# A change to a kernel

A Trainium2 kernel in raw Bass. Each change is traced through the code before it is run; then its result is given, and at the end why.

## The inputs

From the reference program:

~~~python
D_MODEL = 2048
BATCH = 1
SEQ = 128
DEPTH = 1
DEC_BATCH = 1
DEC_SEQ = 512
PAST_LEN = 128
GRID_W = 64
N_HEADS = 12
HEAD_DIM = 128
D_ATTN = N_HEADS * HEAD_DIM
D_SSM = 512
SSM_GROUP = 16
N_GROUPS = D_SSM // SSM_GROUP
STATE_DIM = 64
D_MIX = D_ATTN + D_SSM
D_IN = 3 * D_ATTN + D_SSM
WIN_H = 8
WIN_W = 16
Q_COL_BLOCK = 16
K_COL_BLOCK = 32
N_COL_BLOCKS = GRID_W // Q_COL_BLOCK
CTX_Q_BLOCK = 128
N_EXPERTS = 16
EXPERT_FF = 1024
CAPACITY_FACTOR = 2
EPS = 1e-6
NEG_INF = -1e30
kernel_name = "hymba_natten_s5_ec_diffusion_step"
~~~

The reference program's inputs, by name, type and shape:

~~~text
x_prompt: float32 [1, 128, 2048]
x_sample: float32 [1, 512, 2048]
cache_k: float32 [1, 1, 128, 12, 128]
cache_v: float32 [1, 1, 128, 12, 128]
state_ssm_re: float32 [1, 1, 2, 32, 64]
state_ssm_im: float32 [1, 1, 2, 32, 64]
c: float32 [1, 2048]
c_ctx: float32 [2048]
w_ada: float32 [1, 2048, 12288]
b_ada: float32 [1, 12288]
norm1_g: float32 [1, 2048]
norm2_g: float32 [1, 2048]
w_in: float32 [1, 2048, 5120]
q_norm_g: float32 [1, 128]
k_norm_g: float32 [1, 128]
rel_pos_bias: float32 [1, 12, 15, 31]
ssm_a_re: float32 [1, 2, 32, 64]
ssm_a_im: float32 [1, 2, 32, 64]
ssm_log_dt: float32 [1, 2, 32]
ssm_b_re: float32 [1, 2, 32, 64, 16]
ssm_b_im: float32 [1, 2, 32, 64, 16]
ssm_c_re: float32 [1, 2, 32, 16, 64]
ssm_c_im: float32 [1, 2, 32, 16, 64]
ssm_d: float32 [1, 512]
w_glu: float32 [1, 512, 512]
b_glu: float32 [1, 512]
w_out: float32 [1, 2048, 2048]
w_router: float32 [1, 2048, 16]
w_expert_gate: float32 [1, 16, 2048, 1024]
w_expert_up: float32 [1, 16, 2048, 1024]
w_expert_down: float32 [1, 16, 1024, 2048]
~~~

## The kernel

This version passes the check below. Parts that the changes do not touch are left out, as marked.

~~~python
from contextlib import ExitStack, contextmanager
import math
import numpy as np
import concourse.bass as bass
from concourse import mybir
F32 = mybir.dt.float32
U32 = mybir.dt.uint32
ALU = mybir.AluOpType
ACT = mybir.ActivationFunctionType
AX = mybir.AxisListType.X
P = 128
D = 2048
# ... lines 13 to 15 left out
TOK = N_CTX + N_LAT
TT = TOK // P
GRID_W = 64
ROWS = N_LAT // GRID_W
HEADS = 12
# ... lines 21 to 30 left out
SLOTS = CAP_L + CAP_C
EPS = 1e-6
NEG = -1e30
RPB_W = 31
RPB_H = 15
SPAN = 7 * RPB_W + 32 + 16
RPB_PAD = 16
BANK = 512
ADA_RING = 4
ADA_PIECES = 16
KEY_START = [0, 64, 192, 256]
VARIANT = [0, 1, 1, 2]
SSM_FIRST, SSM_EACH = 4, 6
BIAS_OFF = [16, 8, 0]
START = 12
RING_SLOTS = 7
LATE_PAIRS = 8
LATE_STEP = 12
LATE_HEADS = LATE_STEP * HEADS
LATE_LAST = LATE_HEADS // 16
# ... lines 51 to 56 stand in the diff
BATCH = 8
FAR = 8
BY_VECTOR, BY_SCALAR, BY_POOL = range(0, 32), range(32, CAP_L), range(CAP_L, SLOTS)
INDEX_BOUND = "the table's entries are masked to the range of the columns"
class Chain:
    def __init__(self, eng, sem):
        self.eng, self.sem, self.base, self.k = eng, sem, 0, 0
    def mark(self, ins):
        ins.then_inc(self.sem, 1)
        self.k += 1
    def wait(self):
        self.eng.wait_ge(self.sem, self.base + self.k)
    def link(self, ins):
        self.mark(ins)
        self.wait()
    @contextmanager
    def body(self, i, per):
        start, self.base, self.k = self.base + self.k, self.base + self.k + i * per, 0
        yield
        assert self.k == per, (self.k, per)
        self.base, self.k = start, 0
    def passed(self, n):
        self.base = self.base + n
def trunk_step(nc, t, out):
    ctx = ExitStack()
    with ctx:
# ... lines 83 to 85 left out
        def sem(name):
            return ctx.enter_context(nc.semaphore(name))
# ... lines 88 to 97 left out
        def bank(b, n=BANK, at=0):
            return PS[:, b * BANK + at:b * BANK + at + n]
        consts = sb("consts", [P, 352])
        ident, ones = consts[:, 0:128], consts[:, 128:256]
        masks = consts[:, 256:352].rearrange("p (v k) -> p v k", v=3)
# ... lines 103 to 122 left out
        used = [0]
        def at(start):
            used[0] = start
        def take(n, parts=P):
            a = used[0]
            used[0] += n
            assert used[0] <= 31240, used[0]
            return work[0:parts, a:a + n]
        at(0)
        X_ = take(64 * SSM_C + 16)
        X = X_[:, 0:1024].rearrange("p (g c) -> p g c", c=SSM_C)
        Xs, Y, Ys = [take(1024).rearrange("p (g c) -> p g c", c=SSM_C) for _ in range(3)]
        D9, I9 = [take(576).rearrange("p (g j) -> p g j", j=9) for _ in range(2)]
        Df, If, c8, S8, mag8, H0, mh0 = [take(64) for _ in range(7)]
        sources_end = used[0]
        w_ada_ring = [take(4096).rearrange("p (k n) -> p k n", k=8) for _ in range(ADA_RING)]
        cT_wide = take(KT * 32).rearrange("p (k m) -> p k m", m=32)
        ada_rows = [take(BANK) for _ in range(2)]
        r_are, r_aim = [take(64, 64) for _ in range(2)]
# ... lines 142 to 144 left out
        phase0_end = used[0]
        at(0)
# ... lines 147 to 154 left out
        at(sources_end)
        A2, A1 = [take(2560) for _ in range(2)]
# ... lines 157 to 163 left out
        U, Ur = [take(640).rearrange("p (i n) -> p i n", i=8) for _ in range(2)]
# ... lines 165 to 167 left out
        at(used[0] - 1024)
        u_stage = [take(BANK) for _ in range(2)]
        NW = 5
        ring_at = 31240 - 576 - NW * 1024
        assert ring_at >= used[0]
        at(ring_at)
        w_chunk = [take(1024) for _ in range(NW)]
        phase_tmp = take(576)
        W_tmp = phase_tmp.rearrange("p (i j c) -> p i j c", i=4, j=9)
        at(used[0] - 576)
        fin_rows = [take(64, 64) for _ in range(2)]
        assert ring_at >= phase0_end
        w_glu = work[:, 0:2048].rearrange("p (k n) -> p k n", k=4)
        sig_u = A2.rearrange("p (m t) -> p m t", m=4)
        vS_of = mixT_[:, TOK:13 * TOK].rearrange("p (h t n) -> p h t n", h=HEADS, t=TT)
        gT = mixT_[:, 13 * TOK:17 * TOK].rearrange("p (k t) -> p k t", k=4)
        def mix_at(k):
            return mixT_[:, (k if k < HEADS else k + 1) * TOK:(k + 1 if k < HEADS else k + 2) * TOK]
        at(0)
        late_ring = [take(BANK) for _ in range(3)]
        acc_lat = [take(BANK) for _ in range(2)]
        acc_ctx = [take(BANK) for _ in range(3)]
        prod = [take(BANK) for _ in range(2)]
        row_late = take(BANK)
        late_end = used[0]
# ... lines 193 to 199 stand in the diff
        T1, T2, T4 = [take(1024) for _ in range(3)]
        spans = take(2 * SPAN).rearrange("p (h s) -> p h s", h=2)
        kc_in = [take(128) for _ in range(2)]
        vc = [take(128) for _ in range(2)]
        kcT = [take(128) for _ in range(2)]
        assert used[0] <= ring_at
        at(ring_at)
# ... lines 207 to 213 stand in the diff
        rstd = sq[1]
        keys = take(TOK)
        heads_end = used[0]
        first_half, second_half = slice(0, HALF_T), slice(HALF_T, TOK)
        near_k, far_k = slice(0, 8), slice(8, KT)
        A11, A12 = hT[:, near_k, first_half], hT[:, far_k, first_half]
        A21, A22 = hT[:, near_k, second_half], hT[:, far_k, second_half]
        S3 = A21
        query_rms, query_scale, scaled_max = small[:, 40:45], small[:, 48:53], small[:, 56:58]
        turned_sums = sq[0][:, 0:TT * 32].rearrange("p (k i) -> p k i", k=TT)[:, :, 0]
        ctx_sums = bank(2, P, 3 * P)
        def product_bank(b):
            return bank(b, HALF_T)
        w_out_ring = [work[:, 4096 * b:4096 * b + 4096].rearrange("p (k n) -> p k n", k=8) for b in (2, 4, 5)]
        x1 = hT_[:, :].rearrange("p (t d) -> p t d", t=TT)
        at(late_end)
        gate1 = [take(1024).rearrange("p (c n) -> p c n", c=2)]
        channel_rows = take(BANK, 20)
        late_ring.append(take(BANK))
        assert used[0] <= 8192
        at(7 * 4096)
        affT = take(TOK, 16)
        assert used[0] <= 7 * 4096 + 1024
        at(7 * 4096 + 1024)
# ... lines 238 to 241 left out
        assert used[0] <= 7 * 4096 + 1536, "the context's last gated tile stands behind"
        at(7 * 4096)
        gate1.append(take(1024).rearrange("p (c n) -> p c n", c=2))
        gated = [take(512) for _ in range(2)]
# ... lines 246 to 264 left out
        def router(c, k):
            if c == 0:
                return w_r[:, k, :]
            at_, first, _ = [s for s in context_router if s[1] <= k < s[2]][0]
# ... lines 269 to 275 left out
        row_to = [take(1, SLOTS).bitcast(U32) for _ in range(2)]
        half_row = [take(1, SLOTS).bitcast(U32) for _ in range(2)]
        assert used[0] <= 31240 - 32
# ... lines 279 to 340 left out
        s_cs = sem("s_cs")
        s_Hb = sem("s_Hb")
        s_W = sem("s_W")
        s_k = sem("s_k")
        s_kev = sem("s_kev")
        s_kd = sem("s_kd")
        s_T = sem("s_T")
        s_y = sem("s_y")
        s_yev = sem("s_yev")
        s_yT = sem("s_yT")
        s_g = sem("s_g")
        s_finev = sem("s_finev")
        s_finout = sem("s_finout")
        s_wglu = sem("s_wglu")
        s_glu = sem("s_glu")
        s_sig = sem("s_sig")
        s_mixu = sem("s_mixu")
        s_vout = sem("s_vout")
        s_span = sem("s_span")
        s_padz = sem("s_padz")
# ... lines 361 to 366 stand in the diff
        s_comb = sem("s_comb")
        s_qhalf = sem("s_qhalf")
        s_ksq, KSQ = s_g, 8
        s_qss, QSS = s_xt, 4 * TT
        s_kss = sem("s_kss")
        s_qst, QST = s_xevd, 12
        s_root = sem("s_root")
        s_kn = sem("s_kn")
        s_kcT = sem("s_kcT")
        s_kcev = sem("s_kcev")
        s_knT = sem("s_knT")
        s_knev = sem("s_knev")
        s_late_mm = sem("s_late_mm")
        s_lated = sem("s_lated")
        s_prod = sem("s_prod")
        s_padd = sem("s_padd")
        s_late_row = sem("s_late_row")
        s_sc = sem("s_sc")
        s_mx = sem("s_mx")
        s_ex = sem("s_ex")
        s_pn = sem("s_pn")
        s_pT = sem("s_pT")
        s_pTev = sem("s_pTev")
        s_pv = sem("s_pv")
# ... lines 391 to 431 left out
        s_partial, PARTIAL = s_pTev, 5 * HEADS
        s_rstd, RSTD = s_kn, HEADS
        s_router, ROUTER = s_mx, 5 * HEADS
        s_columns, COLUMNS = s_pv, 5 * HEADS
# ... lines 436 to 471 left out
        def done_gate_up(e):
            return 8 if e == 0 else 12 * e + 7
        def piece_of(r):
            if r < 8:
                return 0, r
            if r >= 12 * EXPERTS - 4:
                return EXPERTS - 1, r - 12 * EXPERTS + 12
            e, j = (r - 8) // 12 + 1, ORDER[(r - 8) % 12]
            return (e if j < 8 else e - 1), j
        def token_at(slot_, v):
            return (tokens_lat if slot_ < CAP_L else tokens_ctx)[:, :, bass.ds(v, 1)]
        def rows_loaded(engine, e, first):
            _, rows = nc.values_load_multi_w_load_instructions(
                top_rows[e:e + 1, first:first + BATCH], engines=[engine], min_val=0,
                max_val=(N_LAT if first < CAP_L else N_CTX) - 1, skip_runtime_bounds_check_because=INDEX_BOUND)
            return rows
        def windows(a):
            if a == 4:
                return [(64, TT - 1, 0, P)]
            first = KEY_START[a]
# ... lines 492 to 499 stand in the diff
        def _(sp):
            for s, n in free:
                sp.sem_inc(s, n)
            sp.dma_start(consts[:, :], t["consts"]).then_inc(s_const, 16)
            for i, s_ in ((0, s_xa), (2, s_xb)):
                n = 2 if i == 0 else 3
                sp.dma_start(mixT_[:, i * D:(i + n) * D].rearrange("p (t d) -> p t d", t=n),
                             t["x"][i * P:(i + n) * P, :].rearrange("(t p) d -> p t d", p=P)).then_inc(s_, 16)
            def ada(n):
                col = BANK * (n // 4) + (D if n % 4 < 2 else 0)
                if n >= ADA_RING:
                    sp.wait_ge(s_ada_mm, n - ADA_RING + 1)
                sp.dma_start(w_ada_ring[n % ADA_RING], w_ada_v[:, 8 * (n % 2):8 * (n % 2) + 8, col:col + BANK])\
                    .then_inc(s_ada[n % ADA_RING], 16)
            def chunk_used(n):
                if n < 8:
                    sp.wait_ge(*((s_wfree, n + 1) if n < 7 else (s_v, TT)))
                else:
                    job, part = n // 4 - 2, n % 4
                    sp.wait_ge(*((s_wfree, 7 + 3 * job + part + 1) if part < 3 else (s_v, TT * (job + 2))))
# ... lines 520 to 579 left out
            def late_bias(j):
                if j:
                    sp.wait_ge(s_late_out, 32 * j)
                for i in range(2):
                    col = 2 * D + (2 * j + i) * BANK
                    sp.dma_start(row_late[64 * i:64 * i + 64], t["b_ada"][:, col:col + BANK].to_broadcast([64, BANK]))\
                        .then_inc(s_brow, 16)
            def head_spans(i, quarters=range(4)):
                if i and 0 in quarters:
                    sp.wait_ge(s_biasm, 2 * i)
                for qc in range(4 * quarters[0], 4 * quarters[-1] + 4):
                    src = bass.AP(t["rpb"].tensor, qc + 2 * i * RPB_W * RPB_H,
                                  [[RPB_W, 8], [RPB_W * RPB_H, 2], [1, SPAN]])
                    sp.dma_start(spans[qc * 8:(qc + 1) * 8, :, :], src).then_inc(s_span, 16)
            def head_cache(h):
                s = h % 2
                if h >= 2:
                    sp.wait_ge(s_kcT, h - 1)
                    sp.wait_ge(s_pv, 5 * h - 5)
                sp.dma_start(kc_in[s], t["cache_k"][:, h * P:(h + 1) * P]).then_inc(s_cache[s], 16)
                sp.dma_start(vc[s], t["cache_v"][:, h * P:(h + 1) * P]).then_inc(s_cache[s], 16)
# ... lines 601 to 612 left out
            for h in range(HEADS):
# ... lines 614 to 629 left out
                for quarter in range(4):
                    late(first + 4 + quarter)
                    if pair is not None:
# ... lines 633 to 638 left out
            def w_out(c):
                n, half = c // 2, c % 2
                if c >= 3:
                    used, used_half = (c - 3) // 2, (c - 3) % 2
                    sp.wait_ge(*((s_omm, START + 5 * (used + 1)) if used_half else (s_wdone, WDONE + used + 1)))
# ... lines 644 to 648 left out
            def gates(n):
                if n >= 2:
                    sp.wait_ge(s_x1, START + 5 * (n - 1))
                for c in range(2):
                    sp.dma_start(gate1[n % 2][:, c, :], mod_d[1 - c:2 - c, 2 * D + n * BANK:2 * D + (n + 1) * BANK]
                                 .to_broadcast([P, BANK])).then_inc(s_g1[n % 2], 16)
            def piece(e, j, r):
                dst = w_ring[r % RING]
                if j < 8:
                    n = 4 // NEAR
                    src = (w_gate_v, w_up_v)[j % 2][:, bass.ds(e, 1), n * (j // 2):n * (j // 2) + n]
                    src = src.rearrange("p e b i n -> p (e b) (i n)")
                    dst = dst.rearrange("p (b n) -> p b n", b=n)
                else:
                    src = w_down_v[:, bass.ds(e, 1), j - 8, :].rearrange("p e n -> p (e n)")
# ... lines 664 to 671 left out
            sp.wait_ge(s_biasm, HEADS)
# ... lines 673 to 676 left out
            sp.wait_ge(s_pv, 5 * HEADS)
# ... lines 678 to 712 left out
        def _(act):
# ... lines 714 to 736 left out
            for i in (3, 4):
                for b in range(4):
                    act.wait_ge(s_xt, 4 * i + b + 1)
                    act.activation(hT[:, 4 * b:4 * b + 4, i * P:(i + 1) * P], bank(b).rearrange("p (k t) -> p k t", k=4),
                                   ACT.Copy).then_inc(s_xev, 1)
# ... lines 742 to 756 left out
            def powers_out(b, to):
                act.wait_ge(s_tabT, b + 1)
                for d, dst in ((0, slice(1, 9)), (1, slice(0, 8))):
                    to_ = to[:, 32 * d:32 * d + 32, dst]
# ... lines 761 to 763 left out
                    act.activation(to_, src, ACT.Copy).then_inc(s_tab, 1)
# ... lines 765 to 770 left out
            for n, dst in enumerate((Df, If, c8, S8, mag8, H0)):
                act.activation(dst, bank(7, 64, 64 * n), ACT.Copy).then_inc(s_tab, 1)
            context_scaled(3)
            def u_out(tt):
# ... lines 775 to 777 left out
                act.activation(u_stage[tt % 2], bank(tt), ACT.Copy).then_inc(s_vev, 1)
                act.wait_ge(s_vev, tt + 1)
                act.dma_start(u_d[tt * P:(tt + 1) * P, :], u_stage[tt % 2]).then_inc(s_ud[tt % 2], 16)
            def v_out(n):
# ... lines 782 to 784 left out
                act.activation(vS_of[:, 2 * j:2 * j + 2, tt, :], bank(g % 2, 256).rearrange("p (h n) -> p h n", h=2),
                               ACT.Copy).then_inc(s_vev, 1)
                if tt == TT - 1:
                    act.wait_ge(s_vev, n + 1)
                    act.dma_start(new_v[:, 256 * j:256 * j + 256].rearrange("p (h n) -> p h n", h=2),
                                  vS_of[:, 2 * j:2 * j + 2, tt, :]).then_inc(s_vout, 16)
# ... lines 791 to 799 left out
            def chunks_turned(m):
# ... lines 801 to 806 left out
                act.activation(uc_turned, uc.rearrange("p s (i c) -> p i s c", i=8), ACT.Copy).then_inc(s_ucT, 1)
            def a_out(m):
# ... lines 809 to 813 left out
                act.activation(U[:, 0:6].rearrange("p i n -> p (i n)"), bank(2, 480), ACT.Copy)
                act.activation(U[:, 6:8].rearrange("p i n -> p (i n)"), bank(3, 160), ACT.Copy).then_inc(s_Uev, 1)
                for b in range(4):
                    act.wait_ge(s_BT, 4 * m + b + 1)
                    act.activation(BT[:, 4 * b:4 * b + 4].rearrange("p e n -> p (e n)"), bank(4 + b), ACT.Copy)\
# ... lines 819 to 821 left out
            def k_out(m):
# ... lines 823 to 825 left out
                act.activation(Ksb[:, :, 0:240], bank(2).rearrange("p (x n) -> p x n", x=2)[:, :, 0:240], ACT.Copy)\
# ... lines 827 to 836 left out
            def y_out_(m):
                act.wait_ge(s_y, m + 1)
                act.wait_ge(s_uT, m + 1)
                act.activation(ysb.rearrange("p (t i c) -> p i t c", t=8, i=8),
                               bank(3, 1024)[0:80, :].rearrange("p (i t c) -> p i t c", i=8, t=8), ACT.Copy).then_inc(s_yev, 1)
# ... lines 842 to 850 left out
            def fin_out():
                act.wait_ge(s_rawT, 5)
                for c in range(2):
                    act.activation(fin_rows[c], bank(2, 64, 64 * c)[0:64, :], ACT.Copy).then_inc(s_finev, 1)
# ... lines 855 to 865 left out
            for g in range(6 * TT):
                m, at_ = (g - SSM_FIRST) // SSM_EACH, (g - SSM_FIRST) % SSM_EACH
                if g == 3:
                    for half, dst in enumerate((Y, Ys)):
                        act.wait_ge(s_rawT, half + 3)
                        act.activation(dst, bank(4 + 2 * half, 1024).rearrange("p (c g) -> p g c", c=SSM_C), ACT.Copy)\
# ... lines 872 to 889 left out
                    fin_out()
                if g >= 28:
                    gate_out(2 * (g - 28))
                    gate_out(2 * (g - 28) + 1)
                v_out(TT + g)
            def slot(g, k):
                if g < 0:
                    return
                gs = g % 2
                if k < 5:
                    n, b = 5 * g + k, (gs + k) % 2
                    act.wait_ge(s_mx, n + 1)
                    if n >= 2:
                        act.wait_ge(s_pT, n - 1)
                    w = 3 * P if k < 4 else P
                    act.activation(probs[b][:, 64:64 + w], bank(6, w), ACT.Exp, bias=scaled_max[:, b:b + 1],
                                   scale=query_scale[:, k:k + 1], accum_out=small[:, 4 + b:5 + b]).then_inc(s_ex, 1)
                if 1 <= k < 6:
                    n = 5 * g + k - 1
                    act.wait_ge(s_pT, n + 1)
# ... lines 910 to 921 stand in the diff
                    act.wait_ge(s_kn, g)
                act.activation(sq[1], keys, ACT.Square).then_inc(s_ksq, 1)
            def first_product(h):
                act.wait_ge(s_part, pieces_done(h, 1))
                act.activation(E1, product_bank(0), ACT.Copy).then_inc(s_first, 1)
            def query_half(h, half):
                if half:
                    act.wait_ge(s_comb, combined(h, 4))
                else:
                    act.wait_ge(s_part, pieces_done(h, 3))
                    if h:
                        act.wait_ge(s_qss, QSS + h)
                src = query_rest if half else product_bank(0)
                cols = second_half if half else first_half
                act.activation(sq[0][:, cols], src, ACT.Square)
                act.activation(qT[h % 2][:, cols], src, ACT.Identity, scale=q_gain[:, :]).then_inc(s_qhalf, 1)
            def roots(g):
                act.wait_ge(s_kss, g + 1)
                act.activation(rstd[:, 0:N_LAT], bank(4), ACT.Sqrt, bias=eps[:, :], scale=1 / HD)
                act.activation(rstd[:, N_LAT:TOK], ctx_sums, ACT.Sqrt, bias=eps[:, :], scale=1 / HD)
                act.wait_ge(s_qst, QST + g + 1)
                act.activation(query_rms, turned_sums, ACT.Sqrt, bias=eps[:, :], scale=1 / HD).then_inc(s_root, 1)
            def key_rows(g):
# ... lines 945 to 948 left out
                act.activation(knat[s], bank(5, P), ACT.Copy).then_inc(s_knev, 1)
# ... lines 950 to 982 left out
            def step(h):
# ... lines 984 to 1001 left out
                if h < HEADS:
                    act.wait_ge(s_kcT, h + 1)
                    act.activation(kcT[h % 2], bank(5, P), ACT.Copy).then_inc(s_kcev, 1)
# ... lines 1005 to 1015 left out
            act.wait_ge(s_pv, 5 * HEADS)
# ... lines 1017 to 1021 left out
            def late_bias(j):
                act.wait_ge(s_late_out, 32 * j)
                for i in range(2):
                    col = 2 * D + (2 * j + i) * BANK
                    act.dma_start(row_late[64 * i:64 * i + 64], t["b_ada"][:, col:col + BANK].to_broadcast([64, BANK]))\
# ... lines 1027 to 1049 left out
            def evacuated(i):
# ... lines 1051 to 1055 left out
                act.activation(x1T(i), bank(5 + i % 2).rearrange("p (k t) -> p k t", k=4), ACT.Copy).then_inc(s_h2Tev, 1)
            def rooted(tt, beside=None):
                square(3, tt)
                if beside is not None:
# ... lines 1060 to 1064 left out
            def partial(tt):
# ... lines 1066 to 1068 left out
                act.activation(partial_logits, bank(7, P, tt * P) if tt < 4 else bank(1, P), ACT.Copy).then_inc(s_partial, 1)
# ... lines 1070 to 1073 left out
            def spread_out(tt):
                act.wait_ge(s_spread, tt + 1)
                act.activation(rstd_rows[tt], bank(1 if tt < 3 else 3, P), ACT.Copy).then_inc(s_spreadev, 1)
# ... lines 1077 to 1145 left out
            def gathered(e):
                s = e % 2
                for first in range(BY_SCALAR.start, BY_SCALAR.stop, BATCH):
                    for i, v in enumerate(rows_loaded(mybir.EngineType.Activation, e, first)):
                        last = act.activation(xsT[s][:, :, first + i:first + i + 1], token_at(first + i, v), ACT.Copy)
# ... lines 1151 to 1160 left out
            act.dma_start(gate2[0:CAP_L, :], mod_d[1:2, 5 * D:6 * D].to_broadcast([CAP_L, D])).then_inc(s_gate2, 16)
            act.dma_start(gate2[CAP_L:SLOTS, :], mod_d[0:1, 5 * D:6 * D].to_broadcast([CAP_C, D])).then_inc(s_gate2, 16)
# ... lines 1163 to 1168 left out
        def _(pe):
# ... lines 1170 to 1384 left out
                        y_(m)
                    elif at_ == 5:
                        y_turned(m)
                if g == 27:
                    pe.wait_ge(s_fin, 4)
                    turn(bank(2, P)[0:64, :], fin[:, :]).then_inc(s_rawT, 1)
                if g >= 28:
                    glu(2 * (g - 28))
                    glu(2 * (g - 28) + 1)
                values(TT + g)
            def slot(g, k):
                if g < 0:
                    return
                gs = g % 2
                if k < 5:
                    n = 5 * g + k
                    if n:
                        pe.wait_ge(s_ex, n)
                    if k == 0:
                        pe.wait_ge(s_kn, g + 1)
# ... lines 1405 to 1411 stand in the diff
                if 1 <= k < 6:
                    n = 5 * g + k - 1
                    pe.wait_ge(s_pn, n + 1)
                    if n:
                        pe.wait_ge(s_pTev, n)
                    for x, (col, _, _, _) in enumerate(windows(k - 1)):
                        last = turn(bank(7, P, x * P), probs[(gs + k - 1) % 2][:, col:col + P])
                    last.then_inc(s_pT, 1)
                if 2 <= k:
                    a, n = k - 2, 5 * g + k - 2
                    pe.wait_ge(s_pTev, n + 1)
                    if a == 0:
                        pe.wait_ge(s_knev, g + 1)
                    elif a == 1 and g + 1 < HEADS:
# ... lines 1426 to 1440 stand in the diff
                    last = pe.matmul(product_bank(b), weights[:, HD * k:HD * k + HD], tokens[:, k, :],
                                     start=(starts and k == 0), stop=(k == 7), skip_group_check=True)
                if done:
                    last.then_inc(s_part, 1)
            def block_landed(n):
                pe.wait_ge(s_raw[n % RAW], RAW_BASE[n % RAW] + 16 * (n // RAW + 1))
            def p1(h, ks):
                if 0 in ks:
                    block_landed(4 * h)
                    pe.wait_ge(*((s_qhalf, 2 * h - 1) if h else (s_vev, 7 * TT - 1)))
                product(h, 0, raw[4 * h % RAW], A11, ks, True, 7 in ks)
            def p6(h):
                pe.wait_ge(s_mid, 2 * h + 1)
                pe.wait_ge(s_sums, SUMS + 2)
                pe.wait_ge(*((s_comb, combined(h - 1, 4)) if h else (s_vev, 7 * TT)))
                product(h, 1, T2, S2, range(8), True, True)
            def p2(h, ks):
                if 0 in ks:
                    block_landed(4 * h + 3)
                    pe.wait_ge(s_first, FIRST + h + 1)
# ... lines 1461 to 1515 left out
            def key_rows(g):
                if g >= 1:
                    pe.wait_ge(s_o, 5 * g)
                turn(bank(5, P), kT[:, N_LAT:TOK]).then_inc(s_knT, 1)
# ... lines 1520 to 1635 left out
            def spread(tt):
# ... lines 1637 to 1640 left out
                pe.matmul(bank(1 if tt < 3 else 3, P), stat[:, tt, 1:2].to_broadcast([P, P]), ident, start=True, stop=True)\
# ... lines 1642 to 1783 left out
        def _(dve):
# ... lines 1785 to 1792 left out
            ch.link(TS_(b_scale_c, b_scale_c, 1.0, None, ALU.add))
            dve.wait_ge(s_const, 16)
            ch.link(dve.tensor_reduce(eye16, ident.rearrange("p (i c) -> p c i", c=SSM_C), AX, ALU.add))
            for m in range(4):
                ch.mark(TS_(diagD[:, m], eye16, ssm_d_c[:, m:m + 1], None, ALU.mult))
            dve.tensor_reduce(sel[:, :], ident.rearrange("p (q r) -> p r q", q=4)[:, 0:2, :], AX, ALU.add).then_inc(s_pcol, 1)
            def discretised():
# ... lines 1800 to 1805 left out
                ch.wait()
# ... lines 1807 to 1810 left out
                ch.link(TS_(r[5], r[3], 1 / (2 * math.pi), MAGIC, ALU.mult, ALU.add))
                ch.link(TS_(r[5], r[5], MAGIC, None, ALU.subtract))
                ch.link(STT(r[4], r[5], -C1, r[3], ALU.mult, ALU.add))
                ch.link(STT(r[4], r[5], -C2, r[4], ALU.mult, ALU.add))
                ch.link(STT(r[4], r[5], -C3, r[4], ALU.mult, ALU.add))
                ch.link(TS_(r[4], r[4], 3.1415925, -3.1415925, ALU.min, ALU.max))
                ch.link(STT(r[5], r[4], -1.0, r[4], ALU.mult, ALU.max))
                TS_(r[5], r[5], -1.0, math.pi / 2, ALU.mult, ALU.add).then_inc(s_rdve, 1)
# ... lines 1819 to 1825 left out
                ch.link(TT_(r[12], r[12], r[13], ALU.add))
# ... lines 1827 to 1831 left out
                ch.mark(TT_(r[10], r[10], r[13], ALU.add))
# ... lines 1833 to 1855 left out
            for g in range(4):
                if g == 1:
                    discretised()
                for part in range(2):
# ... lines 1860 to 1866 left out
                    bias = (b_scale_c, b_shift_c)[part][:, 4 * g:4 * g + 4].unsqueeze(1).to_broadcast([P, 2, 4])
                    dst = (scale1, shift1)[part][:, :].rearrange("p (c k) -> p c k", c=2)[:, :, 4 * g:4 * g + 4]
                    if part == 0:
                        ch.link(TT_(dst, cols, bias, ALU.add))
                        TT_(dst, dst, norm1_c[:, 4 * g:4 * g + 4].unsqueeze(1).to_broadcast([P, 2, 4]), ALU.mult)\
                            .then_inc(s_mods, 1)
                    else:
                        TT_(dst, cols, bias, ALU.add).then_inc(s_mods, 1)
# ... lines 1875 to 1877 left out
                for k in range(4 * g, 4 * g + 4):
                    TS_(hT[:, k, 0:N_LAT], hT[:, k, 0:N_LAT], scale1[:, 16 + k:17 + k], shift1[:, 16 + k:17 + k], ALU.mult,
                        ALU.add).then_inc(s_hlat, 1)
            def groups(x, m):
                return x.rearrange("p (d m i) -> p d m i", d=2, m=4)[:, :, m, :]
            def input_rows():
                dve.wait_ge(s_tab, 10)
                raw = [bank(4 + 2 * x, 1024).rearrange("p (c g) -> p g c", c=SSM_C) for x in range(2)]
                f = [x.unsqueeze(2).to_broadcast([P, 64, SSM_C]) for x in (Df, If)]
# ... lines 1887 to 1893 left out
                ch.wait()
                dve.wait_ge(s_bbar, 2)
                ch.mark(TT_(x_flat, x_flat, scr[0], ALU.add))
                ch.mark(TT_(Xs, Xs, scr[1], ALU.subtract))
                ch.link(TT_(mh0, mag8, H0, ALU.mult))
            def input_matrices(m):
# ... lines 1900 to 1903 left out
                for d in range(2):
                    g = slice(32 * d + 8 * m, 32 * d + 8 * m + 8)
                    dst, tmp = [A[:, 1024 * d:1024 * d + 1024].rearrange("p (i s c) -> p i s c", i=8, s=8) for A in (A2, A1)]
                    for to, tab, src in ((dst, D9, X), (tmp, I9, Xs)):
                        power = tab[:, g, d:d + 8][:, :, ::-1].unsqueeze(3).to_broadcast([P, 8, 8, SSM_C])
                        ch.mark(TT_(to, src[:, g, :].unsqueeze(2).to_broadcast([P, 8, 8, SSM_C]), power, ALU.mult))
                ch.wait()
                TT_(A2[:, 0:2048], A2[:, 0:2048], A1[:, 0:2048], ALU.add).then_inc(s_Bp, 1)
# ... lines 1912 to 1915 left out
            def states(m):
# ... lines 1917 to 1933 left out
                ch.wait()
                dve.wait_ge(s_z, m + 1)
                ch.link(TT_(z1, z1, z2, ALU.add))
                first = z1.rearrange("p (d i n) -> p d i n", d=2, i=8)[:, :, :, 0]
                ch.link(TT_(first, first, groups(mh0, m), ALU.add))
                ch.link(dve.tensor_tensor_scan(G, magT.rearrange("p e n -> p (e n)"), z1, 0.0, ALU.mult, ALU.add))
# ... lines 1940 to 1948 left out
                for d, to, n0 in ((0, H[:, 0, :, 1:64], 0), (0, H[:, 0, :, 65:80], 64),
                                  (1, H[:, 1, :, 0:63][:, :, ::-1], 0), (1, H[:, 1, :, 64:79][:, :, ::-1], 64)):
                    n = to.shape[2]
                    ch.mark(TT_(to, p1[:, d, :, n0:n0 + n], p2[:, d, :, n0:n0 + n], ALU.subtract))
# ... lines 1953 to 1963 left out
            TT_(S1, A21, A22, ALU.add).then_inc(s_sums, 1)
# ... lines 1965 to 1974 left out
                    dve.wait_ge(s_part, pieces_done(h - 1, 2))
                    dve.wait_ge(s_mid, 2 * h)
                TT_(T2, raw[(4 * h + 2) % RAW], T1, ALU.subtract).then_inc(s_mid, 1)
            def fourth_weights(h):
                block_landed(4 * h + 3)
                dve.wait_ge(s_mid, 2 * h + 1)
                if h:
                    dve.wait_ge(s_part, pieces_done(h - 1, 6))
                TT_(T4, raw[(4 * h + 3) % RAW], T2, ALU.subtract).then_inc(s_mid, 1)
            second_weights(0)
            dve.wait_ge(s_glu, 4)
            dve.wait_ge(s_g, 8)
            for mo in range(4):
                dve.wait_ge(s_sig, mo + 1)
                TT_(gT[:, mo], gT[:, mo], sig_u[:, mo], ALU.mult).then_inc(s_mixu, 1)
            dve.wait_ge(s_finout, 32)
            dve.wait_ge(s_yT, 8)
            dve.wait_ge(s_mixu, 4)
            dve.sem_inc(s_padz, 1)
            def third_tokens():
# ... lines 1995 to 2004 stand in the diff
                        late(g + 1, between, 1)
                    return
                gs = g % 2
                if k < 5:
                    n, b = 5 * g + k, (gs + k) % 2
                    dve.wait_ge(s_sc, n + 1)
                    w = 3 * P if k < 4 else P
                    if k < 4:
                        dve.wait_ge(s_biasm, g + 1)
                        ch.link(STT(bank(6, 256), biasm[gs][:, VARIANT[k], :], query_rms[:, k:k + 1], bank(6, 256),
                                    ALU.mult, ALU.add))
                    ch.link(dve.tensor_reduce(small[:, 2 + b:3 + b], bank(6, w), AX, ALU.max, negate=True))
                    TS_(scaled_max[:, b:b + 1], small[:, 2 + b:3 + b], query_scale[:, k:k + 1], None, ALU.mult).then_inc(s_mx, 1)
                if k >= 2:
                    a, n = k - 2, 5 * g + k - 2
                    dve.wait_ge(s_pv, n + 1)
                    dve.tensor_copy(mix_at(g)[:, a * P:(a + 1) * P], bank(5, P)).then_inc(s_o, 1)
                if between is not None:
                    late(g + 1, between, 1)
                if k < 5:
                    dve.wait_ge(s_ex, 5 * g + k + 1)
                    ch.link(dve.reciprocal(small[:, 6 + b:7 + b], small[:, 4 + b:5 + b]))
                    TS_(probs[b][:, 64:64 + w], probs[b][:, 64:64 + w], small[:, 6 + b:7 + b], None, ALU.mult)\
                        .then_inc(s_pn, 1)
            def normed(h):
# ... lines 2030 to 2035 left out
                STT(kT, keys, k_gain, rstd, ALU.mult, ALU.mult).then_inc(s_kn, 1)
            def combine(h, n):
# ... lines 2038 to 2057 left out
                TT_(dst, product_bank(b), other, ALU.add).then_inc(s_comb, 1)
# ... lines 2059 to 2061 left out
            def late_row_added(j, b):
                dve.wait_ge(s_late_mm, j + 1)
                dve.wait_ge(s_brow, BROW + 32 * (j + 1))
                TT_(row_late, bank(b), row_late, ALU.add).then_inc(s_late_row, 1)
            def late_step(m):
# ... lines 2067 to 2069 left out
                if k == 0:
                    if p == LATE_LAST:
                        dve.wait_ge(s_late_mm, p // 2)
                    TS_(acc_bank, w, c, None, ALU.mult).then_inc(s_lated, 1)
                elif k == 15:
                    if p >= 2:
                        dve.wait_ge(s_late_mm, p // 2)
                    dve.wait_ge(s_lated, m)
                    STT(acc_lat[p % 2], w, c, acc_bank, ALU.mult, ALU.add).then_inc(s_lated, 1)
                    dve.wait_ge(s_lated, m + 1)
                else:
                    dve.wait_ge(s_lated, m)
                    STT(acc_bank, w, c, acc_bank, ALU.mult, ALU.add).then_inc(s_lated, 1)
            def late(h, first, n):
                for m in range(LATE_STEP * h + first, LATE_STEP * h + first + n):
                    late_step(m)
            def step(h):
                g, more = h - 1, h < HEADS
                if g >= 0:
                    combine(g, 5)
# ... lines 2090 to 2096 stand in the diff
                    combine(h, 1)
                slot(g, 0, 2)
                late(h, 3, 1)
                slot(g, 1, 4)
                if h in LATE_SUMS:
                    late_row_added(LATE_SUMS[h], 4)
                if more:
                    fourth_weights(h)
                    combine(h, 2)
                slot(g, 2, 5)
                late(h, 6, 1)
                slot(g, 3, 7)
                if more:
                    combine(h, 3)
                slot(g, 4, 8)
                late(h, 9, 1)
                if more:
                    combine(h, 4)
                slot(g, 5)
                if h + 1 < HEADS:
# ... lines 2117 to 2124 left out
            def gain(n, tt):
# ... lines 2126 to 2130 left out
                TT_(xs_, xs_, buf, ALU.add).then_inc(s_x1, 1)
            def rooted(tt):
                dve.wait_ge(s_ss2, START + 15 + tt + 1)
                dve.tensor_reduce(stat[:, tt, 0:1], ssq[:, tt, :], AX, ALU.add).then_inc(s_ssum, 1)
# ... lines 2135 to 2140 left out
            def columns():
# ... lines 2142 to 2147 left out
                ch.mark(dve.tensor_reduce(fold, ident.rearrange("p (q e) -> p e q", q=4)[:, 0:16, :], AX, ALU.add))
                ch.wait()
                for c in range(2):
                    product = gated[1][:, 256 * c:256 * c + 256].rearrange("p (k e) -> p k e", k=KT)
                    ch.mark(TT_(product, w_r, shift_ch[:, c, :].unsqueeze(2).to_broadcast([P, KT, 16]), ALU.mult))
                    ch.mark(STT(by_near(scale_ch, c), by_near(scale_ch, c), 1.0, channels[:, 0], ALU.add, ALU.mult))
                ch.wait()
                for c in range(2):
                    product = gated[1][:, 256 * c:256 * c + 256].rearrange("p (k e) -> p e k", k=KT)
                    last = dve.tensor_reduce(shift_sums[:, c, :], product, AX, ALU.add)
# ... lines 2158 to 2160 left out
                for at_, first, end in context_router:
                    ch.mark(TT_(at_.rearrange("p (k e) -> p k e", e=16), w_r[:, first:end, :],
                                scale_ch[:, 1, first:end].unsqueeze(2).to_broadcast([P, end - first, 16]), ALU.mult))
                ch.wait()
                ch.link(TT_(w_r, w_r, scale_ch[:, 0, :].unsqueeze(2).to_broadcast([P, KT, 16]), ALU.mult))
# ... lines 2166 to 2168 left out
            def soft(tt):
                dve.wait_ge(s_logit, tt + 1)
                ch.link(STT(aff[:, tt, :], bank(0, 16, 16 * tt), stat[:, tt, 1:2], bias_rows[:, 0 if tt < 4 else 1, :],
                            ALU.mult, ALU.add))
# ... lines 2173 to 2175 left out
                TT_(aff[:, tt, :], aff[:, tt, :], stat[:, tt, 4:5].to_broadcast([P, 16]), ALU.mult).then_inc(s_aff, 1)
# ... lines 2177 to 2235 left out
            ch.mark(TS_(top_f[:, CAP_L:SLOTS], top_f[:, CAP_L:SLOTS], float(N_LAT), None, ALU.add))
# ... lines 2237 to 2239 left out
            ch.wait()
# ... lines 2241 to 2248 left out
            for k in range(FAR, KT):
                last = TS_(tokens_of(4, k), tokens_of(4, k), scale_ch[:, 1, k:k + 1], shift_ch[:, 1, k:k + 1], ALU.mult, ALU.add)
# ... lines 2251 to 2256 left out
            ch.wait()
# ... lines 2258 to 2260 left out
            ch.wait()
# ... lines 2262 to 2305 left out
        def _(pool):
            ch = Chain(pool, s_pool)
            TT_ = pool.tensor_tensor
            def complex_product(re, im, a, b, scratch):
# ... lines 2310 to 2315 left out
                ch.link(TT_(im, t0, t1, ALU.add))
# ... lines 2317 to 2325 left out
            for k in (1, 2, 4):
                a = [Q[:, 8 * x:8 * x + k, x] for x in range(2)]
                b = [Q[:, 8 * x + k - 1:8 * x + k, x].to_broadcast([64, k, 64]) for x in range(2)]
# ... lines 2329 to 2340 left out
            def phases(m):
# ... lines 2342 to 2346 left out
                ch.mark(pool.tensor_copy(magT.rearrange("p (d i) n -> p d i n", d=2),
                                         groups(mag8, m).unsqueeze(3).to_broadcast([P, 2, 8, 80])))
                ch.wait()
# ... lines 2350 to 2352 left out
                while k < 64:
                    a = [cs[:, x, :, 0:k] for x in range(2)]
                    b = [cs[:, x, :, k - 1:k].to_broadcast([P, 16, k]) for x in range(2)]
# ... lines 2356 to 2361 left out
                    ch.link(TT_(cs[:, 1, :, k:2 * k], cs[:, 1, :, k:2 * k], tmp, ALU.add))
# ... lines 2363 to 2365 left out
            def output_matrices(m):
# ... lines 2367 to 2370 left out
                for d in range(2):
                    for h in range(2):
# ... lines 2373 to 2375 left out
                        ch.mark(TT_(dst, Y[:, g].unsqueeze(2).to_broadcast(shape), D9[:, g].unsqueeze(3).to_broadcast(shape),
                                    ALU.mult))
                        ch.link(TT_(W_tmp, Ys[:, g].unsqueeze(2).to_broadcast(shape),
                                    I9[:, g].unsqueeze(3).to_broadcast(shape), ALU.mult))
                        ch.link(TT_(dst, dst, W_tmp, ALU.subtract))
                pool.sem_inc(s_W, 1)
            pool.wait_ge(s_bload, 96)
            pool.tensor_scalar(Crows[:, :, 1], Crows[:, :, 1], -1.0, None, ALU.mult).then_inc(s_cneg, 1)
            pool.wait_ge(s_tab, 10)
            ch.link(pool.memset(X_[:, 1024:1040], 0.0))
            pool.wait_ge(s_ada_mm, ADA_PIECES)
            phases(0)
            for m in range(4):
                output_matrices(m)
                if m < 3:
                    phases(m + 1)
            def late(first, n):
                for m in range(first, first + n):
                    p, k = m // 16, m % 16
                    if k:
                        i = 15 * p + k - 1
                        pool.wait_ge(s_prod, m + 1)
                        TT_(acc_ctx[p % 3], acc_ctx[p % 3], prod[i % 2], ALU.add).then_inc(s_padd, 1)
                        pool.wait_ge(s_padd, i + 1)
            def bias(h):
# ... lines 2401 to 2414 stand in the diff
                block_landed(4 * h)
                block_landed(4 * h + 1)
                if h:
                    pool.wait_ge(s_part, pieces_done(h - 1, 5))
                    pool.wait_ge(s_mid, 2 * h)
                TT_(T1, raw[(4 * h + 1) % RAW], raw[4 * h % RAW], ALU.subtract).then_inc(s_near, 1)
                block_landed(4 * h + 2)
                pool.wait_ge(s_near, 2 * h + 1)
                TT_(raw[(4 * h + 1) % RAW], raw[(4 * h + 2) % RAW], raw[(4 * h + 1) % RAW], ALU.subtract).then_inc(s_near, 1)
            pool.wait_ge(s_y, 4)
            near_weights(0)
# ... lines 2426 to 2431 stand in the diff
                late(LATE_STEP * h + 8, 4)
            late(LATE_HEADS, LATE_ALL - LATE_HEADS)
            def normed(tt):
                pool.wait_ge(s_spreadev, tt + 1)
                pool.wait_ge(s_logged, LOGGED + BLOCKS.index((tt, 3)) + 1)
                for ks in [slice(0, KT)] if tt < 4 else [slice(0, FAR), slice(FAR, KT)]:
                    tile_ = tokens_of(tt, ks)
                    TT_(tile_, tile_, rstd_rows[tt].unsqueeze(1).to_broadcast([P, ks.stop - ks.start, P]), ALU.mult)\
                        .then_inc(s_normed, 1)
            def gathered(e):
                s = e % 2
                for first in range(BY_POOL.start, BY_POOL.stop, BATCH):
                    for i, v in enumerate(rows_loaded(mybir.EngineType.Pool, e, first)):
                        last = pool.tensor_copy(xsT[s][:, :, first + i:first + i + 1], token_at(first + i, v))
                last.then_inc(s_bypool, 1)
            def scatter(e, s):
                if e:
                    pool.wait_ge(s_scat, 16 * e)
                pool.sem_inc(s_added, 1)
                pool.tensor_copy(row_to[s], slot_row[:, e:e + 1]).then_inc(s_row_to, 1)
                pool.wait_ge(s_row_to, e + 1)
                pool.wait_ge(s_ye, START + 6 * e + 6)
                pool.indirect_dma_start(y_out, bass.IndirectOffsetOnAxis(ap=row_to[s], axis=0), y_e[s], None,
                                        compute_op=ALU.add).then_inc(s_scat, 16)
            def last_scatter(e, s):
# ... lines 2457 to 2459 left out
                for half, done in enumerate((3, 6)):
                    pool.wait_ge(s_ye, START + 6 * e + done)
                    apart(pool)
                    pool.indirect_dma_start(y_out.rearrange("t (h d) -> (t h) d", h=2),
                                            bass.IndirectOffsetOnAxis(ap=half_row[half], axis=0),
                                            y_e[s][:, half * D // 2:(half + 1) * D // 2], None,
                                            compute_op=ALU.add).then_inc(s_scat, 16)
# ... lines 2467 to 2487 left out
    first = [_np.maximum(q - 8, 0), q, _np.minimum(q + 8, 16)]
# ... lines 2489 to 2521 left out
~~~

## The check

Each version is built for the chip and then run in the instruction-level simulator with its race detector on. The run must end, and the outputs must be finite and agree with the reference within bounds. A version can fail by a data race, a semaphore race, a deadlock, NaN or inf, wrong values, a read of memory that it has not written, or a refusal by the build. The simulator fills memory that was never written with NaN and refuses most reads of bytes that still belong to an earlier tile. The race detector takes semaphore waits and drains, with what follows from them, as order. Queue order serves between TensorE's matmuls and transposes, except in the row-tile case below; on another engine it does not order a compute instruction's write after an earlier compute instruction's read, whatever the distance. It also counts as data races, when nothing orders them, two engines on one PSUM bank and 32-partition quadrant, reads included; two matmuls from different row tiles of one tiling mode into one bank and quadrant; and two Pool instructions in which different Q7 cores both read or both write the same 16 partitions, the cores being counted from each operand's start partition. A wait on an engine's compute instruction covers its earlier compute instructions. Most reads of SBUF or PSUM bytes last written under another tensor's name are refused, padding included.

## Change 1, to the kernel above

~~~diff
--- before.py
+++ after.py
@@ -51,6 +51,7 @@
 LATE_ALL = 16 * 16
 LATE_SUMS = {3: 0, 6: 1, 8: 2, 11: 3}
 HALF_T = TOK // 2
+MIXED = -1
 RAW = 5
 PRODUCTS = 7
 NEAR = 4
@@ -193,7 +194,9 @@
         biasm = [take(768).rearrange("p (v n) -> p v n", v=3) for _ in range(2)]
         E1 = take(HALF_T)
         query_rest = E1
-        assert used[0] <= 8272
+        at(7680)
+        mixed_values = [take(256).rearrange("p (a n) -> p a n", a=2) for _ in range(2)]
+        assert used[0] <= 8192
         at(8272)
         S1, S2, S4 = [take(8 * HALF_T).rearrange("p (k t) -> p k t", k=8) for _ in range(3)]
         raw = [take(1024) for _ in range(RAW)]
@@ -207,7 +210,6 @@
         knat = [take(128) for _ in range(2)]
         probs = [take(448) for _ in range(2)]
         probsT = take(3 * P)
-        probsT_half = take(2 * P)
         qT = [take(TOK) for _ in range(2)]
         kT = take(TOK)
         sq = [take(TOK) for _ in range(2)]
@@ -361,6 +363,7 @@
         s_biasm = sem("s_biasm")
         s_sums, SUMS = s_hlat, KT
         s_near = sem("s_near")
+        s_vmix = sem("s_vmix")
         s_mid = sem("s_mid")
         s_part = sem("s_part")
         s_first, FIRST = s_vev, 7 * TT
@@ -492,8 +495,7 @@
             if first % P == 0:
                 local = [(64, first // P, 0, P), (64 + P, first // P + 1, 0, P)]
             else:
-                return [(0, first // P, 64, P), (P, first // P + 1, 0, P), (64 + 256, None, 0, P),
-                        (2 * P, first // P + 2, 0, 64)]
+                local = [(64, MIXED, 0, P), (64 + P, first // P + 1, 0, P)]
             return local + [(64 + 256, None, 0, P)]
         block = ctx.enter_context(nc.Block())
         @block.sync
@@ -910,12 +912,7 @@
                     if n:
                         act.wait_ge(s_pv, n)
                     w = P * len(windows(k - 1))
-                    if w == 4 * P:
-                        act.activation(probsT_half[64:P, 0:P], bank(7, P)[64:P, :], ACT.Copy)
-                        act.activation(probsT_half[0:64, P:2 * P], bank(7, P, 3 * P)[0:64, :], ACT.Copy)
-                        act.activation(probsT[:, 0:2 * P], bank(7, 2 * P, P), ACT.Copy).then_inc(s_pTev, 1)
-                    else:
-                        act.activation(probsT[:, 0:w], bank(7, w), ACT.Copy).then_inc(s_pTev, 1)
+                    act.activation(probsT[:, 0:w], bank(7, w), ACT.Copy).then_inc(s_pTev, 1)
             def key_squares(g):
                 act.wait_ge(s_comb, combined(g, 5))
                 if g:
@@ -1405,7 +1402,12 @@
                         pe.wait_ge(s_kcev, g + 1)
                     q = qT[gs][:, k * P:(k + 1) * P]
                     if k < 4:
-                        pe.matmul(bank(6, 256), q, kT[:, KEY_START[k]:KEY_START[k] + 256], start=True, stop=True)
+                        first = KEY_START[k]
+                        if first % P:
+                            pe.matmul(bank(6, 64), q, kT[:, first + 192:first + 256], start=True, stop=True)
+                            pe.matmul(bank(6, 192, 64), q, kT[:, first:first + 192], start=True, stop=True)
+                        else:
+                            pe.matmul(bank(6, 256), q, kT[:, first:first + 256], start=True, stop=True)
                         pe.matmul(bank(6, P, 256), q, kcT[gs], start=True, stop=True).then_inc(s_sc, 1)
                     else:
                         pe.matmul(bank(6, P), q, kT[:, N_LAT:TOK], start=True, stop=True).then_inc(s_sc, 1)
@@ -1426,15 +1428,12 @@
                         pe.wait_ge(s_kcev, g + 2)
                     if n:
                         pe.wait_ge(s_o, n)
+                    if a == 1:
+                        pe.wait_ge(s_vmix, g + 1)
                     ws = windows(a)
                     for x, (_, tile, lo, hi) in enumerate(ws):
-                        v = vc[gs] if tile is None else vS_of[:, g, tile, :]
-                        if len(ws) < 4:
-                            p = probsT[:, x * P:(x + 1) * P]
-                        else:
-                            p = {0: probsT_half[:, 0:P], 1: probsT[:, 0:P], 2: probsT[:, P:2 * P],
-                                 3: probsT_half[:, P:2 * P]}[x]
-                        last = pe.matmul(bank(5, P), v, p, start=(x == 0), stop=(x == len(ws) - 1))
+                        v = vc[gs] if tile is None else mixed_values[gs][:, a - 1, :] if tile == MIXED else vS_of[:, g, tile, :]
+                        last = pe.matmul(bank(5, P), v, probsT[:, x * P:(x + 1) * P], start=(x == 0), stop=(x == len(ws) - 1))
                     last.then_inc(s_pv, 1)
             def product(h, b, weights, tokens, ks, starts, done):
                 for k in ks:
@@ -1995,10 +1994,6 @@
                 dve.wait_ge(s_v, 7 * TT)
                 dve.wait_ge(s_sums, SUMS + 3)
                 TT_(S3, A11, A21, ALU.subtract).then_inc(s_sums, 1)
-            def pads():
-                for b in range(2):
-                    ch.mark(dve.memset(probs[b][:, 0:64], 0.0))
-                ch.mark(dve.memset(probsT_half, 0.0))
             def slot(g, k, between=None):
                 if g < 0:
                     if between is not None:
@@ -2090,7 +2085,6 @@
                 late(h, 0, 2)
                 if h == 0:
                     third_tokens()
-                    pads()
                 if g >= 0:
                     normed(g)
                 if more:
@@ -2401,14 +2395,20 @@
                 pool.wait_ge(s_span, 256 * (h // 2 + 1))
                 if h >= 2:
                     pool.wait_ge(s_mx, 5 * h - 5)
-                for v in range(3):
-                    base = spans[:, h % 2, SPAN - 1 - BIAS_OFF[v]:SPAN - BIAS_OFF[v]]
-                    view = bass.AP(base.tensor, base.offset, [list(base.ap[0]), [-1, 32], [-RPB_W, 8]])
-                    last = TT_(biasm[h % 2][:, v, :].rearrange("p (k i) -> p k i", i=8), view,
-                               masks[:, v, :].unsqueeze(2).to_broadcast([P, 32, 8]), ALU.add)
+                for v, to, first, n in ((0, 0, 0, 32), (1, 0, 24, 8), (1, 8, 0, 24), (2, 0, 0, 32)):
+                    base = spans[:, h % 2, SPAN - 1 - BIAS_OFF[v] - first:SPAN - BIAS_OFF[v] - first]
+                    view = bass.AP(base.tensor, base.offset, [list(base.ap[0]), [-1, n], [-RPB_W, 8]])
+                    last = TT_(biasm[h % 2][:, v, 8 * to:8 * to + 8 * n].rearrange("p (k i) -> p k i", i=8), view,
+                               masks[:, v, first:first + n].unsqueeze(2).to_broadcast([P, n, 8]), ALU.add)
                     if v < 2:
                         ch.mark(last)
                 last.then_inc(s_biasm, 1)
+            def values_mixed(h):
+                if h >= 2:
+                    pool.wait_ge(s_pv, 5 * h - 5)
+                ch.mark(pool.tensor_copy(mixed_values[h % 2][0:64], vS_of[0:64, h, 2:4, :]))
+                pool.tensor_copy(mixed_values[h % 2][64:P], vS_of[64:P, h, 0:2, :]).then_inc(s_vmix, 1)
+                ch.wait()
             def block_landed(n):
                 pool.wait_ge(s_raw[n % RAW], RAW_BASE[n % RAW] + 16 * (n // RAW + 1))
             def near_weights(h):
@@ -2426,6 +2426,7 @@
             pool.wait_ge(s_mixu, 4)
             for h in range(HEADS):
                 bias(h)
+                values_mixed(h)
                 late(LATE_STEP * h, 8)
                 if h + 1 < HEADS:
                     near_weights(h + 1)
~~~

### Trace

1. The diff, hunk by hunk.
- `MIXED = -1`: a new tile marker.
- Layout: `mixed_values`, two [P, 2, 128] buffers at `at(7680)` in `work`; the bound 8272 on the end of `E1` is replaced by 8192 on the new buffers.
- `probsT_half` is removed; `qT`, `kT`, `sq`, `keys` move down 256 columns.
- New semaphore `s_vmix`.
- `windows`: unaligned queries (a = 1, 2) get three windows, the first `MIXED`.
- ACT: one copy of bank 7 into `probsT`.
- PE scores: two matmuls into bank 6, columns 0:64 and 64:256.
- PE values: a wait on `s_vmix`, operand `mixed_values[gs][:, a - 1, :]`.
- DVE: `pads()` and its call are removed.
- Pool `bias`: four adds, variant 1 rotated.
- Pool: `values_mixed(h)` reads `vS_of`, writes `mixed_values`; it is called after `bias(h)`.

2. Layout, in fp32 columns of `work`. After `at(0)`: `late_ring` 0:1536, `acc_lat` 1536:2560, `acc_ctx` 2560:4096, `prod` 4096:5120, `row_late` 5120:5632, so `late_end` = 5632. `biasm` fills 5632:7168. `x_` is loaded as 2 + 3 tiles, so TOK = 640 and HALF_T = 320: `E1` is 7168:7488. `mixed_values` is 7680:7936 and 7936:8192; the assertion 8192 <= 8192 holds, and `E1` ends 192 columns short of it.

3. Do the new buffers overlap a later tenant? `gate1[0]` is 5632:6656, `channel_rows` 6656:7168, and `late_ring.append(take(BANK))` is 7168:7680, which ends exactly where `mixed_values` begins. `w_out_ring` uses blocks 2, 4, 5, starting at 8192. Both neighbours touch the range without entering it.

4. Earlier tenant of 7680:8192. `sources_end` = 1040 + 3072 + 1152 + 448 = 5712. `A2` is 5712:8272, `A1` begins at 8272, and `sig_u` is `A2` viewed as [4, 640]. Its last reader is the DVE `TT_(gT[:, mo], gT[:, mo], sig_u[:, mo], ALU.mult).then_inc(s_mixu, 1)`, four times. Pool runs `pool.wait_ge(s_mixu, 4)` before the head loop, so the first write of `values_mixed(0)` follows all four reads. Column 7680 lies in `sig_u[:, 3]` (7632:8272), the fourth increment, which the value 4 covers. Each buffer is then written whole (partitions 0:64 and 64:128, 2 × 128 columns) before PE reads it.

5. Are the values of head h written before Pool reads `vS_of[:, h, 0:4]`? The writer is ACT `v_out(TT + g)` in the loop over g < 30. No wait in `values_mixed` names `s_vev`. Before it, Pool's `near_weights(0)`, `s_mixu` and `bias(0)` stand. `s_mixu` follows `s_sig` of `gate_out` at g = 28, 29, and a wait on an ACT instruction covers ACT's earlier ones, that is `v_out` up to g = 28. Head 0 belongs to the first pair j, far earlier. The final `v_out` (g = 29) belongs to the last pair of heads if j advances with n; lines 782 to 784 that fix j and tt are left out. For h = 10, 11 Pool waits `s_pv >= 45` and `>= 50`, which follow ACT's exp and bank 7 copies of later program order, so that last copy is covered as well.

6. Slot reuse and the count of `s_vmix`. h = 0, 1 write slots 0, 1 without a wait. h = 2 waits `s_pv >= 5`: all five value groups of head 0, among them a = 1, 2, the readers of slot 0. h = 11 waits 50, the end of head 9, slot 1. PE waits `s_vmix >= g + 1` at a = 1; a = 2 follows in PE order. The increment rides on the second copy and covers the first. One engine increments it, one per head, so value g + 1 has one meaning.

7. Can the new waits form a cycle? `values_mixed(h)` needs `s_pv >= 5(h-1)`, the end of head h−2. `bias(h)` just before it already needs `s_mx >= 5h − 5`, the last query tile of head h−2. The remainder of head h−2 (slots k = 5, 6) needs `s_pn`, `s_pTev` and `s_o`; the wait `s_vmix >= h − 1` stands before it, at k = 3 (a = 1), and is given two trips earlier. DVE's late steps in `step(h-1)` run m from 12(h−1) upward; Pool's late adds for those m are in trip h−1, before `values_mixed(h)`. The placement of `slot(g, 6)` on DVE and PE is in lines left out. `head_cache(h)` has the same `s_pv, 5 * h - 5` wait, and nothing printed makes that pv depend on Pool's trip h.

8. Pool instructions and Q7 cores. The Trainium skill, "GPSIMD Engine Reference", warns that consecutive Pool instructions are no barrier between cores. The first copy reads and writes partitions 0:64, the second 64:128: disjoint 16-partition groups, disjoint bytes. Counted from the operand's start, the second copy's cores 0 to 3 touch partitions that cores 4 to 7 touch in the neighbours. Before: the last `bias` add carries `s_biasm`, and Pool does not wait on it itself. It reads `spans` and `masks` and writes `biasm` on all partitions. The first copy starts at 0, so its cores match. The second copy reads and writes 64:128 as cores 0 to 3, with no wait since the bias adds, which read and wrote 64:128 as cores 4 to 7.

9. Does anything close step 8? `ch.mark` only increments. Between `bias(h)` and the copies stands only `pool.wait_ge(s_pv, 5 * h - 5)`, absent for h = 0, 1, and concerning head h−2. The check counts two Pool instructions in which different cores both read or both write the same 16 partitions. The rule names partitions, not bytes. The last bias add writes partitions 64:80 from core 4; `tensor_copy(mixed_values[0][64:P], ...)` writes them from core 0. On the far side, `ch.wait()` counts only the marked instructions: three bias adds and the first copy (k = 4). The second copy increments `s_vmix`, which Pool never waits on. Since `ch.wait()` covers the first copy only, the next add on `acc_ctx`, after `pool.wait_ge(s_prod, m + 1)`, is also unordered with the second copy. Both neighbours conflict at h = 0.

10. PE scores. Three `start=True` matmuls share bank 6 in disjoint columns. The Trainium skill, "PSUM — Partial Sum Buffer", states that `first_mm` clears bits, not data; none accumulates, so all columns stay.

11. Values, a = 1 (first = 64): columns 0:64 are keys 256:320, tile 2 lower half; 64:128 are keys 64:128, tile 0 upper half; `mixed_values[:, 0]` holds tile 2 on 0:64 and tile 0 on 64:128. a = 2 (first = 192): keys 384:448 and 192:256, tiles 3 and 1, as in index 1; the second window is tile 2. The bias puts k 24:32 first, 64 columns, matching.

12. Removed pads. Every window now starts at column 64 or later, so `probs[:, 0:64]` is never read. `pads` held marks and no waits.

13. Weighing. Layout, counts, values and the removed pads close. The unclosed place is the second Pool copy, starting at partition 64, next to full-width Pool instructions with no wait on either side, at h = 0 on every schedule. A detector that also requires overlapping bytes would let it through. The forecast is a data race under the Q7 core rule.

Verdict before the run: it fails with a data race (chance of passing: 40 in 100).

### Result

The version failed with a data race.

~~~text
RaceCondition: Serialization hazard (Pool instruction with Q7 core 4 reading SBUF partitions 64-79 then Pool instruction with Q7 core 0 reading SBUF partitions 64-79): the earlier instruction is Pool instruction #273 and engine Pool is only synchronized with Pool instructions through #268 when the current instruction issues; two Q7 cores both reading, or both writing, the same 16 SBUF partitions at the same time can corrupt data and hang the Pool engine (seen on trn2 hardware). Make the Pool engine wait for the earlier instruction's completion before it issues the current one.
Earlier instruction:
I-30355 :  PL TensorTensor out=[dt.float32@work_set+6144:[[31240, 128], [1, 256]]] in=[dt.float32@work_set+24408:[[31240, 128], [-1, 32], [-31, 8]], dt.float32@consts_set+320:[[352, 128], [1, 32], [0, 8]]] op=AluOpType.add  update:S[s_biasm]++1
Current instruction:
I-30357 :  PL TensorCopy out=[dt.float32@work_set+2007040:[[31240, 64], [1, 256]]] in=[dt.float32@mixT__set+696960:[[10880, 64], [1, 256]]]  update:S[s_vmix]++1
~~~

## Trying a fix

Steps 8 and 9 found it. At h = 0, Pool #273, I-30355, is the last `biasm` add: core 4 reads partitions 64-79. I-30357, the `[64:P]` copy, reads them with core 0, while Pool is synchronized only through #268. The following full-width Pool instructions need a wait too.

~~~diff
--- before.py
+++ after.py
@@ -2405,9 +2405,10 @@
                 last.then_inc(s_biasm, 1)
             def values_mixed(h):
+                pool.wait_ge(s_biasm, h + 1)
                 if h >= 2:
                     pool.wait_ge(s_pv, 5 * h - 5)
                 ch.mark(pool.tensor_copy(mixed_values[h % 2][0:64], vS_of[0:64, h, 2:4, :]))
                 pool.tensor_copy(mixed_values[h % 2][64:P], vS_of[64:P, h, 0:2, :]).then_inc(s_vmix, 1)
-                ch.wait()
+                pool.wait_ge(s_vmix, h + 1)
             def block_landed(n):
                 pool.wait_ge(s_raw[n % RAW], RAW_BASE[n % RAW] + 16 * (n // RAW + 1))
~~~

The wait for `s_biasm` at h + 1 completes the last bias add and everything before it on Pool. The wait for `s_vmix` at h + 1 completes both copies before `late`, so it also replaces `ch.wait()`. Both counts come from Pool instructions already issued, once per head, so no cycle arises. The two copies touch disjoint partitions. The remaining risk is a second fault in the moved buffers, or in the unprinted lines, that the first one hid. Chance of passing: 88 in 100.

The patched version passed the check.

The run shows that no race or further fault is left in the simulator with both waits in place. The wait on `s_biasm` is the one that orders the reported pair; the wait on `s_vmix` comes after that pair and orders the second copy before the following adds; the patched version was not run on a chip. The patch cures the fault. It gives up Pool's overlap of both copies with the last bias add, though the first copy, whose cores match, needed no wait, and of the second copy with the adds of `late`. The `s_vmix` hunk was not tested alone.

## Why change 1 failed

The rule comes from the message and the check: two Pool instructions in which different Q7 cores both read, or both write, the same 16 partitions need a wait between them, whatever the bytes. The cores are counted from each operand's start partition. In the passing kernel the bias adds had no copy starting at partition 64 beside them, so the cores matched.

The message says such a pair can corrupt data and hang Pool, as seen on trn2 hardware. This kernel was not run on a chip.

The trace in hindsight. Steps 8 and 9 decided it. Step 9 argued the write side; the message reports the read side. Step 9's "three bias adds and the first copy (k = 4)" counts the marks of one trip; the counter itself already holds the marks of Pool's earlier phases and runs on across trips. Step 13's doubt, "also requires overlapping bytes", is settled: reads of `work` and `consts` against a read of `mixT_` sufficed. The second conflict, the copy against the following `acc_ctx` add, was not run alone; the patched version waits on `s_vmix` there. Steps 5 and 7 rested on left-out lines.

To carry over. When a change adds a Pool compute instruction, count its Q7 cores from each operand's start partition and compare them with those of every Pool instruction, before or after it, from which no wait for the earlier instruction's completion separates it. Where different cores both read, or both write, the same 16 partitions, Pool must wait for the earlier instruction's completion, even where the tensors differ. Where the cores match or the partitions are disjoint, this rule asks for no wait. `ch.mark` alone orders nothing.
